# A change to a kernel

A Trainium2 kernel in raw Bass. Each change is traced through the code before it is run; then its result is given, and at the end why.

## The inputs

From the reference program:

~~~python
D_MODEL = 1024
BATCH = 1
SEQ = 256
DEPTH = 1
DEC_BATCH = 1
DEC_SEQ = 64
PAST_LEN = 128
CHUNK = 64
GLA_HEADS = 4
GLA_DK = D_MODEL // 2 // GLA_HEADS
GLA_DV = D_MODEL // GLA_HEADS
GLA_RANK = 16
GLA_GATE_NORM = 16.0
GLA_NORM_EPS = 1e-5
RWKV_HEAD = 64
RWKV_DIM = D_MODEL
RWKV_HEADS = RWKV_DIM // RWKV_HEAD
RWKV_W_RANK = 64
RWKV_A_RANK = 64
RWKV_G_RANK = 128
RWKV_GN_EPS = 64e-5
SSM_INNER = 2 * D_MODEL
SSM_HEADDIM = 64
SSM_HEADS = SSM_INNER // SSM_HEADDIM
SSM_GROUPS = 4
SSM_STATE = 128
SSM_CONV = 4
SSM_CONV_DIM = SSM_INNER + 2 * SSM_GROUPS * SSM_STATE
SSM_NORM_EPS = 1e-5
N_EXPERTS = 64
TOP_K = 8
N_EXPERT_GROUPS = 8
TOPK_GROUPS = 4
D_EXPERT = D_MODEL // 4
D_SHARED = D_EXPERT
ROUTED_SCALE = 2.5
MOE_BLOCK = 256
DN_ALPHA = (2.0 * DEPTH) ** 0.25
DN_BETA = (8.0 * DEPTH) ** -0.25
LN_EPS = 1e-5
N_GATE = 3 * D_MODEL
GLA_PROJ = 2 * GLA_HEADS * GLA_DK + 2 * GLA_HEADS * GLA_DV + GLA_RANK
SSM_PROJ = SSM_INNER + SSM_CONV_DIM + SSM_HEADS
~~~

The reference program's inputs, by name, type and shape:

~~~text
x_prompt: float32 [1, 256, 1024]
x_sample: float32 [1, 64, 1024]
state_gla: float32 [1, 1, 4, 128, 256]
state_rwkv: float32 [1, 1, 16, 64, 64]
state_rwkv_shift: float32 [1, 1, 1, 3328]
state_ssm: float32 [1, 1, 32, 64, 128]
state_ssm_conv: float32 [1, 1, 3, 3072]
ln_in_g: float32 [1024]
ln_in_b: float32 [1024]
w_in: float32 [1, 1024, 14640]
gla_wa2: float32 [1, 16, 512]
gla_ba: float32 [1, 512]
gla_norm_g: float32 [1, 256]
gla_wo: float32 [1, 1024, 1024]
rwkv_mu: float32 [1, 3328]
rwkv_w0: float32 [1, 1024]
rwkv_w2: float32 [1, 64, 1024]
rwkv_a0: float32 [1, 1024]
rwkv_a2: float32 [1, 64, 1024]
rwkv_g2: float32 [1, 128, 1024]
rwkv_k_k: float32 [1, 1024]
rwkv_k_a: float32 [1, 1024]
rwkv_r_k: float32 [1, 16, 64]
rwkv_ln_g: float32 [1, 1024]
rwkv_ln_b: float32 [1, 1024]
rwkv_wo: float32 [1, 1024, 1024]
ssm_conv_w: float32 [1, 4, 3072]
ssm_conv_b: float32 [1, 3072]
ssm_dt_bias: float32 [1, 32]
ssm_a_log: float32 [1, 32]
ssm_d: float32 [1, 32]
ssm_norm_g: float32 [1, 2048]
ssm_wo: float32 [1, 2048, 1024]
w_out: float32 [1, 1024, 1024]
ln1_g: float32 [1, 1024]
ln1_b: float32 [1, 1024]
w_router: float32 [1, 1024, 64]
router_bias: float32 [1, 64]
exp_w1: float32 [1, 64, 1024, 256]
exp_w3: float32 [1, 64, 1024, 256]
exp_w2: float32 [1, 64, 256, 1024]
sh_w1: float32 [1, 1024, 256]
sh_w3: float32 [1, 1024, 256]
sh_w2: float32 [1, 256, 1024]
ln2_g: float32 [1, 1024]
ln2_b: float32 [1, 1024]
~~~

## The kernel

This version passes the check below. Parts that the changes do not touch are left out, as marked.

~~~python
import concourse.bass as bass
from concourse import mybir
from contextlib import ExitStack
FP32 = mybir.dt.float32
I32 = mybir.dt.int32
ALU = mybir.AluOpType
ACT = mybir.ActivationFunctionType
AX = mybir.AxisListType
D = 1024
KT = D // 128
NTOK = 320
TT3 = 3
L = 64
NCH = NTOK // L
# ... lines 15 to 23 left out
NT = 115
# ... lines 25 to 37 left out
NV = 245
C_ID, C_ONE, C_BLK, C_M2, C_ML, C_E, C_RST, C_LH, C_PM, C_SEL, C_TRI, C_IOTA = (
    0, 128, 256, 384, 512, 576, 640, 1152, 1280, 1296, 1328, 1456)
NC = 1456 + NTOK
# ... lines 42 to 50 left out
SLOTS = NTOK * TOPK
# ... lines 52 to 54 left out
def hybrid_layer(nc, io):
    ctx = ExitStack()
    with ctx:
        sems = {}
        def sem(name):
            if name not in sems:
                sems[name] = ctx.enter_context(nc.semaphore(name))
            return sems[name]
        ut = nc.dram_tensor("projected", (NT, 128, NCH, CW), FP32, kind="Internal").ap()
        slots = nc.dram_tensor("expert_rows", (SLOTS, D), FP32, kind="Internal").ap()
        PS = ctx.enter_context(nc.psum_tensor("PS", [128, 8, 512], FP32))
        def sb(name, *shape):
            return ctx.enter_context(nc.sbuf_tensor(name, [128, *shape], FP32))
        CON = sb("constants", NC)
        VEC = sb("feature_vectors", NV)
        HISTS = sb("history", NT, 2, HIST)
        H0 = sb("h0", TT3, D)
        H0T = sb("h0T", KT, NTOK)
        REGION = sb("region", 53100 - (NC + NV + NT * 6 + TT3 * D + KT * NTOK))
        ID, ONE, BLK = (CON[:, c:c + 128] for c in (C_ID, C_ONE, C_BLK))
        M2, ML, E = CON[:, C_M2:C_M2 + 128], CON[:, C_ML:C_ML + 64], CON[:, C_E:C_E + 64]
# ... lines 76 to 82 left out
        def take(*shape):
            n = size(shape)
            v = REGION[:, at[0]:at[0] + n]
            at[0] += n
            return shaped(v, *shape)
        def shaped(v, *shape):
            names = "abcd"[:len(shape)]
            if len(shape) <= 1:
                return v
            return v.rearrange(f"p ({' '.join(names)}) -> p {' '.join(names)}",
                               **{k: s for k, s in zip(names[1:], shape[1:])})
        def vec(a, n, w):
            return VEC[:, a:a + n].unsqueeze(2).to_broadcast([128, n, w])
        def over(ap, n, m, w):
            return ap.unsqueeze(1).to_broadcast([128, n, w])
        def head(ap, h):
            return ap[64 * h:64 * h + 64]
        def half(ap, h):
# ... lines 101 to 106 stand in the diff
        WR = take(RING, KT, 128)
        STG = take(RING, NCH, CW)
        OT = take(32, NTOK)
        mixer_base = at[0]
        USS = take(2, 26, L)
        LOW, GS = take(L), take(L)
        (WS, AS, CS, GP, G, GI, KK, SQ, K2, KA, TA, BQ, BV, YS) = (take(8, L) for _ in range(14))
# ... lines 114 to 120 stand in the diff
        GATE, BVL, RN, ZERO = take(8, L), take(8, L), take(8, L), take(D)
        CV, CVO = take(RING, NCH, L), take(2, 24, HIST)
        assert at[0] <= REGION.shape[1], at[0]
        LORA, G2 = (OT[:, 16:].rearrange("p a b -> p (a b)")[:, k * D:k * D + D] for k in range(2))
# ... lines 125 to 189 left out
            return e.value_load(FLAG[0:1, 0:1], min_val=0, max_val=1)
        LNB = shaped(REGION[:, mixer_base:mixer_base + 2 * D], 2, D)
# ... lines 192 to 197 stand in the diff
            e.drain().then_inc(sem("phase_over"), 1)
            e.wait_ge(sem("phase_over"), ENG * k)
        @block.sync
# ... lines 201 to 210 stand in the diff
                    sp.wait_ge(sem("tile_done"), n - RING + 1)
# ... lines 212 to 219 stand in the diff
            sp.dma_start(G2, io['small_w'][:, 2 * D:3 * D]).then_inc(sem("small_w_in"), 16)
# ... lines 221 to 227 left out
            def chunk_rows(c):
                if c > 1:
                    sp.wait_ge(sem("rw_ops"), c - 1)
                    sp.wait_ge(sem("rw_vtok"), c - 1)
                sp.dma_start(USS[:, c % 2], ut[0:26, :, c, HIST:CW].rearrange("t p w -> p t w")).then_inc(sem(f"rw_us{c % 2}"), 16)
# ... lines 233 to 235 left out
            def state_out(s):
                sp.wait_ge(sem("rw_state"), NPC + 1 + s)
                sp.dma_start(io['out_rwkv'][s], SS).then_inc(sem("state_out"), 16)
                sp.wait_ge(sem("state_out"), 16 * (s + 1))
# ... lines 240 to 245 stand in the diff
                sp.dma_start(io['out_shift'][s], SHO[:, s]).then_inc(sem("last_rows_out"), 16)
# ... lines 247 to 255 left out
            sp.dma_start(SS, io['st_rwkv']).then_inc(sem("state_in"), 16)
# ... lines 257 to 266 left out
            sp.wait_ge(sem("rw_ops"), NCH)
            sp.wait_ge(sem("rw_vtok"), NCH)
# ... lines 269 to 273 left out
            for s in range(2):
                sp.dma_start(io['out_conv'][s], CVO[:, s]).then_inc(sem("last_rows_out"), 16)
# ... lines 276 to 286 left out
            def ssm_out(s):
                sp.wait_ge(sem("ss_state"), (NPC if s == 0 else NCH) + 1)
                sp.dma_start(io['out_ssm'][s], SN).then_inc(sem("state_out"), 16)
# ... lines 290 to 297 left out
            sp.dma_start(SN, io['st_ssm']).then_inc(sem("state_in"), 16)
# ... lines 299 to 302 left out
            sp.dma_start(WA2, io['small_w'][:, 3 * D:3 * D + 512]).then_inc(sem("small_w_in"), 16)
            for i in range(RING):
                sp.wait_ge(sem(f"store_done{i}"), 16 * ((N_G0 + RING - 1 - i) // RING + 1))
            def gla(c):
                sp.wait_ge(sem("rows_free"), c + (NCH + 2))
                sp.dma_start(UA, ut[T_MISC, :, c, HIST:CW]).then_inc(sem("rows_in"), 16)
                sp.wait_ge(sem("gate_silu"), c + NCH)
# ... lines 310 to 312 left out
            def gla_out(s):
                sp.wait_ge(sem("gl_state"), (NPC if s == 0 else NCH) + 1)
                sp.dma_start(io['out_gla'][s], SG).then_inc(sem("state_out"), 16)
# ... lines 316 to 331 left out
                sp.dma_start(LN1[:, k, :], io['lnv'][2 + k:3 + k, :].to_broadcast([128, D])).then_inc(sem("ln_in"), 16)
# ... lines 333 to 358 left out
            sp.dma_start(WRT, io['w_router']).then_inc(sem("router_in"), 16)
            sp.dma_start(RB, io['router_bias'].to_broadcast([128, NE])).then_inc(sem("router_in"), 16)
            sp.wait_ge(sem("merged"), 8)
            sp.dma_start(slot[1][1], io['moe_w'][NE, :, :]).then_inc(sem("shared_in"), 16)
            def up_weights(e, r, i):
                sp.dma_start(W13[r][i], io['moe_w'][e, :, 0:4096]).then_inc(sem(f"weights_in{r}"), 16)
            def down_weights(e, r, i):
                sp.dma_start(W2[r][i], io['moe_w'][e, :, 4096:6144]).then_inc(sem(DOWN_IN[r]), 16)
            for e in (0, 1, 2, 4, 5, 3):
                if e == 4:
                    sp.wait_ge(sem("w_out_done"), TT3)
# ... lines 370 to 373 left out
            for k in range(2):
                sp.dma_start(LN2[:, k, :], io['lnv'][4 + k:5 + k, :].to_broadcast([128, D])).then_inc(sem("ln_in"), 16)
# ... lines 376 to 383 left out
            def rows_in(k):
                t, w = k // 2, 128 if k < 4 else 64
                rows = slots[t * 1024:t * 1024 + w * 8, :].rearrange("(p k) d -> p k d", k=8)
                sp.dma_start(ROWS[k][0:w], rows[:, k % 2 * 4:k % 2 * 4 + 4, :]).then_inc(sem(f"rows_in{k}"), 16)
# ... lines 388 to 393 left out
            rows = slots[2048:SLOTS, :].rearrange("(p k) d -> p k d", k=8)
            for h in range(2):
                sp.dma_start(head(ROWS[4], h), rows[:, 4 * h:4 * h + 4, :]).then_inc(sem("halves_in"), 16)
# ... lines 397 to 410 left out
            for t in range(TT3):
# ... lines 412 to 416 left out
                sp.dma_start(io['out_y'][t, 0:w], ACC[0:w, t, :]).then_inc(sem("y_out"), 16)
            sp.wait_ge(sem("y_out"), 16 * TT3)
        @block.tensor
        def _(pe):
            mm, turned = nc.tensor.matmul, nc.tensor.transpose
            def project(m, i):
                n = m * RING + i
                pe.wait_ge(sem(f"weights_in{i}"), (m + 1) * 16)
                pe.wait_ge(sem("tile_moved"), n + 1)
# ... lines 426 to 455 stand in the diff
                pe.wait_ge(sem("rw_low"), c + 1)
                for j in range(8):
                    for q in range(2):
                        for h in range(2):
# ... lines 460 to 473 stand in the diff
                one = c + 1
                fill(0)
                if c == 0:
                    fill(1)
                    pe.wait_ge(sem("rw_ssc"), 1)
                    values(0)
                    front_bonus(0)
# ... lines 481 to 507 stand in the diff
                        fill(5)
                    if r == 0:
# ... lines 510 to 542 stand in the diff
                pe.wait_ge(sem("rw_copied"), c * 4 + 3)
                mm(bank(3), BLK, YS.rearrange("p a b -> p (a b)"), **full).then_inc(sem("rw_solved"), 1)
# ... lines 545 to 555 stand in the diff
            for n in range(N_S0, N_S0 + HEAD_S // 2):
                project(n // RING, n % RING)
            meet(pe, 2)
            def ssm(c):
# ... lines 560 to 595 left out
                for j in range(16):
                    for h in range(2):
                        last = mm(head(low, h)[:, j], head(XDT, h)[:, j], head(SEG, h)[:, j], **full)
# ... lines 599 to 605 stand in the diff
                        last = mm(w[:, h, 4 * g:4 * g + 4], head(BTM, h)[:, g], head(XET, h)[:, 4 * g:4 * g + 4], **full)
                last.then_inc(sem("state_sums"), 1)
                pe.wait_ge(sem("squares"), one)
                w = bank(5, 4, L, n=256)
# ... lines 610 to 621 left out
            def gla(c):
# ... lines 623 to 626 left out
                pe.wait_ge(sem("rows_in"), one * 32 + 16 * NCH)
# ... lines 628 to 636 left out
                last.then_inc(sem("gl_v"), 1)
# ... lines 638 to 673 left out
                pe.wait_ge(sem("squares"), NCH + one)
# ... lines 675 to 716 left out
            def route(t):
                w = 128 if t < 2 else 64
                pe.wait_ge(sem("h_ready"), TT3 + t + 1)
# ... lines 720 to 726 stand in the diff
            w_out(0)
# ... lines 728 to 734 left out
            for f in (2, 3, 0, 1):
                if f == 0:
                    pe.wait_ge(sem("scores"), TT3)
# ... lines 738 to 759 left out
            pe.wait_ge(sem("shared_free"), TT3 + 2)
# ... lines 761 to 792 left out
            def hidden(n, r, loads):
# ... lines 794 to 796 left out
                for k in range(KT):
                    for i in range(2):
                        last = mm(PS[tiles(i), 2, :], XE[:, k, tiles(i)], W13[r][i][:, k * 512:k * 512 + 512],
# ... lines 800 to 811 stand in the diff
                for h in range(2):
                    for f in range(2):
                        for i in range(2):
                            last = mm(PS[tiles(i), 5 + h, :], HIDT[:, f, tiles(i)],
# ... lines 816 to 853 left out
            with pe.If(more > 0):
                pe.wait_ge(sem("added"), TT3)
# ... lines 856 to 864 left out
        def _(act):
            def a_(out, in_, f, **kw):
                return nc.scalar.activation(out, in_, f, **kw)
            def root(x, asked, n, done):
                act.wait_ge(sem(asked), n)
# ... lines 870 to 880 stand in the diff
            nc.scalar.sem_inc(sem("tile_moved"), 2)
            def move(m, i):
# ... lines 883 to 886 left out
                src = bank(6 + i % 2, NCH, L, n=NTOK)
# ... lines 888 to 914 left out
            def front_decay(c):
                act.wait_ge(sem("rw_wa"), c + 1)
# ... lines 917 to 925 left out
            def rwkv(c, late, ahead):
                def fill(f):
                    move(c * (FILL // RING) + (N_RW + f) // RING, (N_RW + f) % RING)
# ... lines 929 to 948 stand in the diff
                    if r == 0 and late:
                        root(TA, "rw_varc", c, "rw_rstd")
                    if r == 1 and ahead:
# ... lines 952 to 958 stand in the diff
                fill(5)
# ... lines 960 to 981 left out
            nc.scalar.sem_inc(sem("ss_bcs"), 1)
# ... lines 983 to 988 left out
            def ssm(c):
# ... lines 990 to 1013 left out
                act.drain().then_inc(sem("ss_btm"), 1)
# ... lines 1015 to 1029 left out
            def gla(c):
# ... lines 1031 to 1034 left out
                act.wait_ge(sem("rows_in"), one * 32 + 16 * NCH)
                act.wait_ge(sem("gl_out"), one)
                act.wait_ge(sem("softplus_in"), NCH + one)
                a_(LB4, AB4, ACT.Exp, scale=-1.0)
# ... lines 1039 to 1045 stand in the diff
                act.wait_ge(sem("gl_cs"), one)
                a_(EG, CS4, ACT.Exp, scale=1.0 / 16)
                a_(EI, CS4, ACT.Exp, scale=-1.0 / 16)
                a_(EE, EE, ACT.Exp, scale=1.0 / 16)
# ... lines 1050 to 1068 left out
            def route(t):
                w = 128 if t < 2 else 64
                act.wait_ge(sem("h_turned"), TT3 + t + 1)
                a_(H0T[:, :, t * 128:t * 128 + w], banks(2 * t, 2, KT, 128)[:, :, 0:w], ACT.Copy)
                act.drain().then_inc(sem("h0T_ready"), 1)
# ... lines 1074 to 1086 left out
            nc.scalar.sem_inc(sem("x_left"), 1)
            def x_step(n):
                act.wait_ge(sem("x_half"), n + 1)
                a_(XE[:, 0:4], bank(0, 4, 128), ACT.Copy)
                act.drain().then_inc(sem("x_left"), 1)
            def silu_step(n):
                act.wait_ge(sem("hid_done"), n + 1)
# ... lines 1094 to 1100 stand in the diff
                act.wait_ge(sem("pair_done"), n + 1)
                act.wait_ge(sem("rows_out"), n + 1)
                a_(Y[:, p, 512:D], PS[:, 6, :], ACT.Copy, scale=GA[:, p:p + 1])
# ... lines 1104 to 1120 left out
            for t in range(TT3):
                w = 128 if t < 2 else 64
                act.wait_ge(sem("ln_var"), 2 * TT3 + t + 1)
# ... lines 1124 to 1128 left out
                act.drain().then_inc(sem("ln_rstd"), 1)
        @block.vector
        def _(dve):
            def tt(out, a, b, op):
                return dve.tensor_tensor(out, a, b, op)
            def ts(out, a, s1, s2, op0, op1=None):
                return dve.tensor_scalar(out, a, s1, s2, op0, op1) if op1 is not None else \
                    dve.tensor_scalar(out, a, s1, s2, op0)
            def stt(out, a, s, b, op0, op1):
                return dve.scalar_tensor_tensor(out=out, in0=a, scalar=s, in1=b, op0=op0, op1=op1)
            mul, add, sub, mx = ALU.mult, ALU.add, ALU.subtract, ALU.max
            def layer_norm(X, t, g, b, n_ln, BN=BN, MV=MV, RS=RS, w=128, eps=1e-5):
                X, BN, MV, RS, g, b = X[0:w], BN[0:w], MV[0:w], RS[0:w], g[0:w], b[0:w]
                for k in range(2):
                    dve.bn_stats(BN[:, t, k, :], X[:, t, k * 512:k * 512 + 512])
                dve.drain()
                dve.bn_aggr(MV[:, t, :], BN[:, t, :, :].rearrange("p a b -> p (a b)"))
                dve.drain()
                ts(RS[:, t:t + 1], MV[:, t, 1:2], eps, None, add)
                dve.drain()
                dve.reciprocal(RS[:, t:t + 1], RS[:, t:t + 1])
                dve.drain().then_inc(sem("ln_var"), 1)
                dve.wait_ge(sem("ln_rstd"), n_ln)
                ts(X[:, t, :], X[:, t, :], MV[:, t, 0:1], RS[:, t:t + 1], sub, mul)
                dve.drain()
                tt(X[:, t, :], X[:, t, :], g, mul)
                dve.drain()
                tt(X[:, t, :], X[:, t, :], b, add)
                return dve.drain()
# ... lines 1158 to 1168 stand in the diff
                now, out = STG[:, i, :, HIST:CW], CV[:, i]
                dve.wait_ge(sem("tile_moved"), n + 3)
                tt(out, STG[:, i, :, HIST - 1:CW - 1], now, sub)
# ... lines 1172 to 1177 left out
            nc.vector.sem_inc(sem("rw_state"), 1)
            dve.wait_ge(sem("consts_in"), 16)
            b = [bank(k, 8, L) for k in range(6)]
            rows = lambda c, k: USS[:, c % 2, 8 * k:8 * k + 8]
            def convolve(n):
# ... lines 1183 to 1194 left out
                nc.vector.sem_inc(sem(f"store_done{i}"), 16)
            def front_rates(c):
                dve.wait_ge(sem("rw_pre"), 2 * c + 1)
# ... lines 1198 to 1205 stand in the diff
            def front_sums(c):
                dve.wait_ge(sem("rw_sig"), c + 1)
                dve.tensor_tensor_scan(CS.rearrange("p a b -> p (a b)"), CON[:, C_RST:C_RST + 512],
# ... lines 1209 to 1212 left out
            def front_keys(c):
# ... lines 1214 to 1221 left out
                tt(BQ, rows(c, 0), K2, mul)
                dve.drain()
                tt(BQ, BQ, vec(V_RK, 8, L), mul)
# ... lines 1225 to 1231 stand in the diff
            def rwkv(c, late, ahead):
                one = c + 1
                dve.wait_ge(sem("rw_exp"), one)
                stt(AR[:, :, 0, :], KK, -1.0, GP, mul, mul)
# ... lines 1236 to 1241 left out
                dve.wait_ge(sem("rw_scores"), c * 3 + 1)
# ... lines 1243 to 1246 left out
                dve.wait_ge(sem("rw_scores"), c * 3 + 2)
# ... lines 1248 to 1251 left out
                dve.tensor_copy(PTT[:, :, 0, :], SB[:, :, 0, :])
                tt(PTT[:, :, 1, :], SB[:, :, 0, :], over(E, 8, 0, L), add)
# ... lines 1254 to 1275 stand in the diff
                        convolve(N_RW + c * FILL + rd - 1)
                    if rd == 0 and late:
                        late_root()
# ... lines 1279 to 1305 stand in the diff
                dve.wait_ge(sem("rw_solved"), c * 6 + 5)
                stt(YS, b[3], -1.0 / 64, YS, mul, add)
                dve.drain()
                tt(SQ, YS, YS, mul)
# ... lines 1310 to 1320 stand in the diff
                convolve(n)
# ... lines 1322 to 1336 left out
            nc.vector.sem_inc(sem("ss_z_free"), 1)
# ... lines 1338 to 1498 left out
            dve.wait_ge(sem("ln_in"), 64)
# ... lines 1500 to 1512 left out
                nc.vector.sem_inc(sem("h_ready"), 1)
# ... lines 1514 to 1629 left out
                dve.drain().then_inc(sem("hid_ready"), 1)
# ... lines 1631 to 1682 left out
            dve.wait_ge(sem("ln_in"), 96)
            def normed(t, w):
                dve.wait_ge(sem("ln_rstd"), 2 * TT3 + t + 1)
# ... lines 1686 to 1691 left out
            for t in range(TT3):
# ... lines 1693 to 1702 left out
                dve.drain().then_inc(sem("ln_var"), 1)
                if t:
                    normed(t - 1, 128)
# ... lines 1706 to 1714 stand in the diff
                pool.drain()
                ptt(SQ, KK, KK, mul)
# ... lines 1717 to 1765 left out
            def scatter(m, p, n):
                pool.wait_ge(sem("y_left"), n + 2)
                pool.wait_ge(sem("y_right"), n + 2)
                nc.gpsimd.sem_inc(sem("rows_taken"), 1)
# ... lines 1770 to 1773 left out
                nc.gpsimd.sem_inc(sem("rows_out"), 1)
# ... lines 1775 to 1778 left out
            for k in range(4):
                pool.wait_ge(sem(f"rows_in{k}"), 16)
                sum_rows(pool, k, slice(SHARE[k], D)).then_inc(sem("rows_summed"), 1)
            pool.wait_ge(sem("halves_in"), 32)
            fold_rows(pool, ROWS[4][:, :, SHARE[4]:D]).then_inc(sem("rows_summed"), 1)
            with pool.If(more > 0):
                pool.wait_ge(sem("tokens"), TT3)
                nc.gpsimd.sem_inc(sem("rows_out"), 2)
# ... lines 1787 to 1896 left out
def kernel(**inputs):
# ... lines 1898 to 1903 left out
    io = {k: nc.dram_tensor(k, v.shape, _mybir.dt.from_np(v.dtype), kind="ExternalInput").ap() for k, v in a.items()}
    for n, s in _OUTS:
        io['out_' + n] = nc.dram_tensor('out_' + n, s, _mybir.dt.float32, kind="ExternalOutput").ap()
# ... lines 1907 to 1919 left out
~~~

## The check

Each version is built for the chip and then run in the instruction-level simulator with its race detector on. The run must end, and the outputs must be finite and agree with the reference within bounds. A version can fail by a data race, a semaphore race, a deadlock, NaN or inf, wrong values, a read of memory that it has not written, or a refusal by the build. The simulator fills memory that was never written with NaN and refuses most reads of bytes that still belong to an earlier tile. The race detector takes semaphore waits and drains, with what follows from them, as order. Queue order serves between TensorE's matmuls and transposes, except in the row-tile case below; on another engine it does not order a compute instruction's write after an earlier compute instruction's read, whatever the distance. It also counts as data races, when nothing orders them, two engines on one PSUM bank and 32-partition quadrant, reads included; two matmuls from different row tiles of one tiling mode into one bank and quadrant; and two Pool instructions in which different Q7 cores both read or both write the same 16 partitions, the cores being counted from each operand's start partition. A wait on an engine's compute instruction covers its earlier compute instructions. Most reads of SBUF or PSUM bytes last written under another tensor's name are refused, padding included.

## Change 1, to the kernel above

~~~diff
--- before.py
+++ after.py
@@ -101,6 +101,12 @@
             return ap[64 * h:64 * h + 64, :, 64 * h:64 * h + 64]
         def bank(b, *shape, n=512):
             return shaped(PS[:, b, 0:n], *shape)
+        def split(b, o=0):
+            return lambda j: shaped(PS[:, b + j // 4, o:o + 256], 4, L)[:, j % 4]
+        def pair(b, o=0):
+            return PS[:, b:b + 2, o:o + 256]
+        def in_two(ap):
+            return ap.rearrange("p (a b) c -> p a (b c)", a=2)
         def banks(b, k, *shape):
             v = PS[:, b:b + k, :].rearrange("p b n -> p (b n)")
             return shaped(v, *shape)
@@ -114,7 +120,7 @@
         AR = take(8, 2, L)
         BIN, KIN, BTOK, KTOK, TT = (take(8, L) for _ in range(5))
         VS, XS, SAS, SS = (take(8, L) for _ in range(4))
-        PSK = take(2, 8, L)
+        PSK, PSI = take(2, 8, L), take(2, 8, L)
         SB, SK = take(8, 2, L), take(8, 2, L)
         PTT = take(8, 2, L)
         SHO, GLAST, GSL = take(2, 26), take(8), take(L)
@@ -192,6 +198,9 @@
         BN = shaped(REGION[:, mixer_base + 2 * D:mixer_base + 2 * D + 36], 3, 2, 6)
         MV = shaped(REGION[:, mixer_base + 2 * D + 36:mixer_base + 2 * D + 42], 3, 2)
         RS = REGION[:, mixer_base + 2 * D + 42:mixer_base + 2 * D + 45]
+        GBR = REGION[0:16, mixer_base + 2 * D + 48:mixer_base + 2 * D + 176]
+        GB = REGION[:, mixer_base + 2 * D + 176:mixer_base + 2 * D + 192]
+        EVICTED = 2 * TT3 - 1
         block = ctx.enter_context(nc.Block())
         ENG = 4
         def meet(e, k):
@@ -201,10 +210,9 @@
         def _(sp):
             x = io['x'].rearrange("t p d -> p t d")
             sp.dma_start(H0[:, 0, :], x[:, 0, :]).then_inc(sem("x_first"), 16)
-            for k in range(2):
-                sp.dma_start(LNB[:, k, :], io['lnv'][k:k + 1, :].to_broadcast([128, D])).then_inc(sem("ln_in"), 16)
+            sp.dma_start(ID, io['consts'][:, C_ID:C_ID + 128]).then_inc(sem("ident_in"), 16)
+            sp.dma_start(GBR, io['lnv'][0:2, :].rearrange("r (k f) -> (r k) f", f=128)).then_inc(sem("ident_in"), 16)
             sp.dma_start(H0[:, 1:, :], x[:, 1:, :]).then_inc(sem("x_rest"), 16)
-            sp.dma_start(CON[:, :], io['consts']).then_inc(sem("consts_in"), 16)
             def weights(m, i, first=False):
                 n = m * RING + i
                 if not first:
@@ -212,8 +220,11 @@
                 sp.dma_start(WR[:, i, :, :], io['w_in'][n, :, :, :]).then_inc(sem(f"weights_in{i}"), 16)
             for i in range(RING):
                 weights(0, i, first=True)
+            sp.dma_start(CON[:, 128:], io['consts'][:, 128:]).then_inc(sem("consts_in"), 16)
             sp.dma_start(VEC[:, :], io['vecs']).then_inc(sem("vectors_in"), 16)
             sp.dma_start(HISTS[:, :, :, :], io['hist']).then_inc(sem("vectors_in"), 16)
+            for k in range(2):
+                sp.dma_start(LNB[:, k, :], io['lnv'][k:k + 1, :].to_broadcast([128, D])).then_inc(sem("ln_in"), 16)
             for k in range(2):
                 sp.dma_start(LORA[64 * k:64 * k + 64], io['small_w'][64 * k:64 * k + 64, k * D:k * D + D]
                              ).then_inc(sem("small_w_in"), 16)
@@ -240,6 +251,7 @@
             def clear_rows(c):
                 for a in range(7 * c, min(7 * c + 7, SLOTS // 128)):
                     sp.dma_start(slots[a * 128:a * 128 + 128, :], ZERO).then_inc(sem("slots_zero"), 16)
+            sp.wait_ge(sem("h_kept"), 1)
             chunk_rows(0)
             sp.wait_ge(sem("zeroed"), 1)
             for s in range(2):
@@ -426,30 +438,34 @@
                 for k in range(KT):
                     last = mm(PS[:, 6 + i % 2, 0:NTOK], WR[:, i, k, :], H0T[:, k, :], start=(k == 0), stop=(k == KT - 1))
                 last.then_inc(sem("tile_done"), 1)
-            pe.wait_ge(sem("consts_in"), 16)
+            pe.wait_ge(sem("ident_in"), 32)
+            turned(PS[:, 6, 0:16], GBR, ID[0:16, 0:16]).then_inc(sem("affine_turned"), 1)
             for t in range(TT3):
                 w = 128 if t < 2 else 64
                 pe.wait_ge(sem("h_ready"), t + 1)
                 for k in range(KT):
                     last = turned(bank(2 * t + k // 4, 4, 128)[:, k % 4], H0[:, t, k * 128:k * 128 + 128], ID)
                 last.then_inc(sem("h_turned"), 1)
-            pe.wait_ge(sem("h0T_ready"), TT3)
+            pe.wait_ge(sem("h0T_ready"), EVICTED)
+            pe.wait_ge(sem("consts_in"), 16)
             with pe.Fori(0, PRE // RING) as m:
                 for i in range(RING):
                     project(m, i)
             meet(pe, 1)
             pe.wait_ge(sem("small_w_in"), 48)
             full = dict(start=True, stop=True)
-            def heads(out, lhs, rhs, **kw):
-                for j in range(8):
-                    for h in range(2):
-                        last = mm(head(out(j), h), head(lhs(j), h), head(rhs(j), h), **kw)
+            def heads(out, lhs, rhs, across, **kw):
+                for a in range(4):
+                    for j in (a, 4 + a):
+                        for x in range(2):
+                            last = mm(head(out(j), 1 - x if across and j > 3 else x), head(lhs(j), x), head(rhs(j), x), **kw)
                 return last
-            def heads_onto(out, lhs, rhs, first, end):
-                for j in range(8):
-                    for h in range(2):
-                        last = mm(head(out(j), h), head(lhs(j), h), head(rhs(j), h), start=first and j == 0, stop=end,
-                                  skip_group_check=True)
+            def heads_onto(out, lhs, rhs, across, first, end):
+                for a in range(4):
+                    for j in (a, 4 + a):
+                        for x in range(2):
+                            last = mm(head(out(j), 1 - x if across and j > 3 else x), head(lhs(j), x), head(rhs(j), x),
+                                      start=first and a == 0, stop=end, skip_group_check=True)
                 return last
             b = [bank(k, 8, L) for k in range(6)]
             def front_lora(c):
@@ -460,14 +476,16 @@
                             o = j * 128 + 64 * (h ^ q)
                             last = mm(head(b[2 + h][:, j], h ^ q), LORA[64 * h:64 * h + 64, o:o + 64], head(LOW, h), **full)
                 last.then_inc(sem("rw_pre"), 1)
+            def front_norms(c):
                 pe.wait_ge(sem("rw_sq"), c + 1)
-                mm(bank(5), BLK, SQ.rearrange("p a b -> p (a b)"), **full).then_inc(sem("rw_pre"), 1)
+                pe.wait_ge(sem("rw_wa"), c + 1)
+                mm(bank(2), BLK, SQ.rearrange("p a b -> p (a b)"), **full).then_inc(sem("rw_pre"), 1)
             def front_bonus(c):
                 pe.wait_ge(sem("rw_bq"), c + 1)
-                mm(bank(3), BLK, BQ.rearrange("p a b -> p (a b)"), **full).then_inc(sem("rw_bonus"), 1)
+                mm(bank(5 if c else 3), BLK, BQ.rearrange("p a b -> p (a b)"), **full).then_inc(sem("rw_bonus"), 1)
             def values(c):
                 pe.wait_ge(sem(f"rw_us{c % 2}"), c // 2 * 16 + 16)
-                heads(lambda j: b[5][:, j], lambda j: USS[:, c % 2, 16 + j], lambda j: E, **full).then_inc(sem("rw_vtok"), 1)
+                heads(split(4), lambda j: USS[:, c % 2, 16 + j], lambda j: E, True, **full).then_inc(sem("rw_vtok"), 1)
             def rwkv(c, ahead):
                 def fill(f):
                     project(c * (FILL // RING) + (N_RW + f) // RING, (N_RW + f) % RING)
@@ -481,27 +499,33 @@
                 pe.wait_ge(sem("rw_ops"), one)
                 w = banks(0, 2, 8, 2, L)
                 for u, lhs in ((w, BIN), (banks(2, 2, 8, 2, L), KIN)):
-                    heads(lambda j: u[:, j], lambda j: lhs[:, j], lambda j: AR[:, j], **full).then_inc(sem("rw_scores"), 1)
+                    heads(lambda j: u[:, j], lambda j: lhs[:, j], lambda j: AR[:, j], True, **full).then_inc(sem("rw_scores"), 1)
                 if c > 0:
                     fill(1)
                 pe.wait_ge(sem("rw_masked"), c * 2 + 1)
-                heads(lambda j: b[4][:, j], lambda j: SB[:, j, 0], lambda j: E, **full).then_inc(sem("rw_scores"), 1)
+                pe.wait_ge(sem("ss_btm"), one)
+                heads(split(4), lambda j: SB[:, j, 0], lambda j: E, False, **full).then_inc(sem("rw_scores"), 1)
                 pe.wait_ge(sem("rw_masked"), c * 2 + 2)
-                heads(lambda j: b[2][:, j], lambda j: BIN[:, j], lambda j: E, **full)
-                heads(lambda j: b[3][:, j], lambda j: KIN[:, j], lambda j: E, **full).then_inc(sem("rw_bktok"), 1)
+                heads(split(2), lambda j: BIN[:, j], lambda j: E, True, **full)
+                heads(split(2, 256), lambda j: KIN[:, j], lambda j: E, True, **full).then_inc(sem("rw_bktok"), 1)
                 for r in range(6):
                     pe.wait_ge(sem("rw_psk"), c * 6 + (r + 1))
                     if r == 0:
-                        pe.wait_ge(sem("rw_lv"), c * 6 + 1)
+                        pe.wait_ge(sem("rw_lv"), one)
                     elif r < 5:
                         pe.wait_ge(sem("rw_lva"), c * 4 + r)
                     if r < 5:
-                        heads(lambda j: b[4][:, j], lambda j: PTT[:, j, 0], lambda j: PSK[:, r % 2, j],
+                        heads(split(4), lambda j: PTT[:, j, 0], lambda j: PSK[:, r % 2, j], r > 0,
                               **full).then_inc(sem("rw_power"), 1)
-                    pe.wait_ge(sem("rw_lv"), c * 6 + (r + 1))
-                    cols = slice(0, 1) if r == 0 else slice(0, 2) if r < 4 else slice(1, 2)
-                    heads(lambda j: w[:, j, cols], lambda j: PSK[:, r % 2, j], lambda j: PTT[:, j, cols],
-                          **full).then_inc(sem("rw_inverse"), 1)
+                    if r > 1:
+                        pe.wait_ge(sem("hidt_ready"), c * 4 + (r - 1))
+                    if r < 4:
+                        heads(lambda j: w[:, j, 0], lambda j: PSK[:, r % 2, j], lambda j: PTT[:, j, 0], r > 0,
+                              **full).then_inc(sem("hid_turned"), 1)
+                    if r > 0:
+                        pe.wait_ge(sem("hid_ready"), c * 5 + r)
+                        heads(lambda j: w[:, j, 1], lambda j: PSI[:, r % 2, j], lambda j: PTT[:, j, 1], True,
+                              **full).then_inc(sem("rw_inverse"), 1)
                     if r < 3:
                         fill(2 + r)
                     if r == 4:
@@ -510,33 +534,32 @@
                         pe.wait_ge(sem("rw_tok"), one)
                         if ahead:
                             front_lora(c + 1)
+                    if r == 2 and ahead:
+                        front_norms(c + 1)
                     if r == 3:
-                        if ahead:
-                            pe.wait_ge(sem("rw_ssc"), c + 2)
                         for j in range(8):
                             for q in range(2):
                                 o = j * 128 + 64 * q
-                                last = mm(head(b[5][:, j], q), G2[:, o:o + 64], GSL, **full)
+                                last = mm(head(b[3][:, j], q), G2[:, o:o + 64], GSL, **full)
                         last.then_inc(sem("rw_gate"), 1)
+                heads_onto(split(4), lambda j: SK[:, j, 0], lambda j: VS[:, j], True, True, False).then_inc(sem("gl_v"), 1)
                 pe.wait_ge(sem("rw_gated"), one)
                 pe.wait_ge(sem("rw_state"), one)
                 if c == NPC:
                     pe.wait_ge(sem("state_in"), 16)
-                heads_onto(lambda j: b[5][:, j], lambda j: SK[:, j, 0], lambda j: VS[:, j], True, False)
-                heads_onto(lambda j: b[5][:, j], lambda j: AR[:, j, 0], lambda j: SS[:, j], False, True
-                           ).then_inc(sem("rw_solved"), 1)
+                pe.wait_ge(sem("gl_v"), c * 2 + 1)
+                heads_onto(split(4), lambda j: AR[:, j, 0], lambda j: SS[:, j], False, False, True).then_inc(sem("rw_solved"), 1)
                 pe.wait_ge(sem("rw_tt"), one)
-                heads_onto(lambda j: b[0][:, j], lambda j: SS[:, j], lambda j: AR[:, j, 1], True, False)
-                heads_onto(lambda j: b[0][:, j], lambda j: VS[:, j], lambda j: SK[:, j, 1], False, False)
+                heads_onto(split(0), lambda j: SS[:, j], lambda j: AR[:, j, 1], False, True, False).then_inc(sem("gl_v"), 1)
                 pe.wait_ge(sem("rw_copied"), c * 4 + 1)
-                heads(lambda j: b[4][:, j], lambda j: TT[:, j], lambda j: XS[:, j], **full).then_inc(sem("rw_solved"), 1)
-                heads_onto(lambda j: b[2][:, j], lambda j: KTOK[:, j], lambda j: VS[:, j], True, False)
+                heads(split(4), lambda j: TT[:, j], lambda j: XS[:, j], True, **full).then_inc(sem("rw_solved"), 1)
+                heads_onto(split(2), lambda j: KTOK[:, j], lambda j: VS[:, j], True, True, False)
                 fill(6)
+                pe.wait_ge(sem("gl_v"), c * 2 + 2)
+                heads_onto(split(0), lambda j: VS[:, j], lambda j: SK[:, j, 1], True, False, False)
                 pe.wait_ge(sem("rw_copied"), c * 4 + 2)
-                heads_onto(lambda j: b[2][:, j], lambda j: BTOK[:, j], lambda j: SAS[:, j], False, True
-                           ).then_inc(sem("rw_solved"), 1)
-                heads_onto(lambda j: b[0][:, j], lambda j: SAS[:, j], lambda j: SB[:, j, 1], False, True
-                           ).then_inc(sem("rw_solved"), 1)
+                heads_onto(split(2), lambda j: BTOK[:, j], lambda j: SAS[:, j], True, False, True).then_inc(sem("rw_solved"), 1)
+                heads_onto(split(0), lambda j: SAS[:, j], lambda j: SB[:, j, 1], True, False, True).then_inc(sem("rw_solved"), 1)
                 if ahead:
                     front_bonus(c + 1)
                 fill(7)
@@ -545,11 +568,12 @@
                 if ahead:
                     values(c + 1)
                 pe.wait_ge(sem("rw_copied"), c * 4 + 4)
-                mm(bank(4), BLK, SQ.rearrange("p a b -> p (a b)"), **full).then_inc(sem("rw_solved"), 1)
+                mm(bank(2), BLK, SQ.rearrange("p a b -> p (a b)"), **full).then_inc(sem("rw_solved"), 1)
             for n in range(PRE, N_RW):
                 project(n // RING, n % RING)
                 if n == PRE + 1:
                     front_lora(0)
+                    front_norms(0)
             for c in range(NPC):
                 rwkv(c, True)
             rwkv(NPC, False)
@@ -599,7 +623,7 @@
                 last.then_inc(sem("mixed"), 1)
                 fill(2)
                 pe.wait_ge(sem("ss_yr"), one)
-                pe.wait_ge(sem("ss_btm"), one)
+                pe.wait_ge(sem("ss_btm"), NCH + one)
                 w = banks(0, 4, 2, 16, L)
                 for g in range(4):
                     for h in range(2):
@@ -720,7 +744,7 @@
                 for k in range(KT):
                     last = turned(bank(2 * t + k // 4, 4, 128)[:, k % 4], H0[:, t, k * 128:k * 128 + 128], ID)
                 last.then_inc(sem("h_turned"), 1)
-                pe.wait_ge(sem("h0T_ready"), TT3 + t + 1)
+                pe.wait_ge(sem("h0T_ready"), EVICTED + t + 1)
                 for k in range(KT):
                     last = mm(PS[0:w, 2 * t, 0:NE], H0T[:, k, t * 128:t * 128 + w], WRT[:, k, :], start=(k == 0), stop=(k == KT - 1))
                 last.then_inc(sem("logits"), 1)
@@ -800,12 +824,12 @@
                                   start=(k == 0), stop=(k == KT - 1))
                 last.then_inc(sem("hid_done"), 1)
             def turn(n):
-                pe.wait_ge(sem("hid_ready"), n + 1)
+                pe.wait_ge(sem("hid_ready"), n + (5 * NCH + 1))
                 for f in range(2):
                     last = turned(PS[:, 3, f * 128:f * 128 + 128], HID[:, f * 128:f * 128 + 128], ID)
                 last.then_inc(sem("hid_turned"), 1)
             def down(n, r, loads):
-                pe.wait_ge(sem("hidt_ready"), n + 1)
+                pe.wait_ge(sem("hidt_ready"), n + (4 * NCH + 1))
                 pe.wait_ge(sem(DOWN_IN[r]), loads * 32 + DOWN_BASE[r])
                 pe.wait_ge(sem("y_left"), n + 1)
                 pe.wait_ge(sem("y_right"), n + 1)
@@ -870,11 +894,14 @@
                 a_(x, x, ACT.Sqrt)
                 act.drain().then_inc(sem(done), 1)
             for t in range(TT3):
+                root(RS[:, t:t + 1], "ln_var", t + 1, "ln_rstd")
+            for t in range(TT3):
                 w = 128 if t < 2 else 64
-                root(RS[:, t:t + 1], "ln_var", t + 1, "ln_rstd")
                 act.wait_ge(sem("h_turned"), t + 1)
-                src = banks(2 * t, 2, KT, 128)
-                a_(H0T[:, :, t * 128:t * 128 + w], src[:, :, 0:w], ACT.Copy).then_inc(sem("h0T_ready"), 1)
+                for k in range(KT if t == 0 else KT // 2):
+                    a_(H0T[:, k, t * 128:t * 128 + w], banks(2 * t, 2, KT, 128)[:, k, 0:w], ACT.Identity,
+                       scale=GB[:, k:k + 1], bias=GB[:, KT + k:KT + k + 1])
+                act.drain().then_inc(sem("h0T_ready"), 1)
             act.wait_ge(sem("vectors_in"), 32)
             for i in range(RING):
                 nc.scalar.sem_inc(sem(f"store_done{i}"), 16)
@@ -929,20 +956,26 @@
                 one, w = c + 1, banks(0, 2, 8, 2, L)
                 a_(GSL, GS, ACT.Copy)
                 act.wait_ge(sem("rw_vtok"), one)
-                a_(VS, b[5], ACT.Copy)
+                a_(in_two(VS), pair(4), ACT.Copy)
+                act.drain().then_inc(sem("ss_btm"), 1)
                 fill(0)
                 fill(1)
                 act.wait_ge(sem("rw_bktok"), one)
-                a_(BTOK, b[2], ACT.Copy)
-                a_(KTOK, b[3], ACT.Copy)
+                a_(in_two(BTOK), pair(2), ACT.Copy)
+                a_(in_two(KTOK), pair(2, 256), ACT.Copy)
                 act.drain().then_inc(sem("rw_tok"), 1)
-                for r in range(4):
-                    act.wait_ge(sem("rw_inverse"), c * 6 + (r + 1))
-                    a_(PTT[:, :, 0, :], w[:, :, 0], ACT.Copy)
-                    act.drain().then_inc(sem("rw_lva"), 1)
+                for r in range(5):
+                    if r < 4:
+                        act.wait_ge(sem("hid_turned"), c * 4 + (r + 1))
+                        a_(PTT[:, :, 0, :], w[:, :, 0], ACT.Copy)
+                        act.drain().then_inc(sem("rw_lva"), 1)
+                    if r > 0:
+                        act.wait_ge(sem("rw_inverse"), c * 5 + r)
+                        a_(PTT[:, :, 1, :], w[:, :, 1], ACT.Copy)
+                        act.drain().then_inc(sem("hidt_ready"), 1)
                     if r == 0 and ahead:
                         front_low(c + 1)
-                    if r == 2 and ahead:
+                    if r == 3 and ahead:
                         root(RN, "rw_ssc", c + 2, "rw_rn")
                     if r < 3:
                         fill(2 + r)
@@ -952,7 +985,7 @@
                         front_decay(c + 1)
                 act.wait_ge(sem("rw_late"), one)
                 act.wait_ge(sem("rw_gate"), one)
-                a_(GATE, b[5], ACT.Copy)
+                a_(GATE, b[3], ACT.Copy)
                 act.drain().then_inc(sem("rw_gated"), 1)
                 if ahead:
                     front_exp(c + 1)
@@ -1039,7 +1072,7 @@
                 act.drain()
                 a_(LB4, LB4, ACT.Ln, bias=1.0)
                 act.drain().then_inc(sem("softplus_out"), 1)
-                act.wait_ge(sem("gl_v"), one)
+                act.wait_ge(sem("gl_v"), 2 * NCH + one)
                 a_(VT, bank(1, 4, 128), ACT.Copy)
                 act.drain().then_inc(sem("gl_vt"), 1)
                 fill(0)
@@ -1094,7 +1127,7 @@
                 a_(SIL, PS[:, 2, 0:256], ACT.Silu)
                 act.drain().then_inc(sem("silu_ready"), 1)
             def turn_step(n):
-                act.wait_ge(sem("hid_turned"), n + 1)
+                act.wait_ge(sem("hid_turned"), n + (4 * NCH + 1))
                 a_(HIDT, bank(3, 2, 128, n=256), ACT.Copy)
                 act.drain().then_inc(sem("hidt_ready"), 1)
             def y_step(n, p):
@@ -1158,11 +1191,41 @@
             dve.memset(SS, 0.0)
             dve.memset(ZERO, 0.0)
             dve.drain().then_inc(sem("zeroed"), 1)
-            dve.wait_ge(sem("ln_in"), 32)
-            for t in range(TT3):
-                if t < 2:
-                    dve.wait_ge(sem("x_rest" if t else "x_first"), 16)
-                layer_norm(H0, t, LNB[:, 0, :], LNB[:, 1, :], t + 1).then_inc(sem("h_ready"), 1)
+            def spread(t):
+                w = 128 if t < 2 else 64
+                for k in range(2):
+                    dve.bn_stats(BN[0:w, t, k, :], H0[0:w, t, k * 512:k * 512 + 512])
+                dve.drain()
+                dve.bn_aggr(MV[0:w, t, :], BN[0:w, t, :, :].rearrange("p a b -> p (a b)"))
+                dve.drain()
+                ts(RS[0:w, t:t + 1], MV[0:w, t, 1:2], 1e-5, None, add)
+                dve.drain()
+                dve.reciprocal(RS[0:w, t:t + 1], RS[0:w, t:t + 1])
+                dve.drain().then_inc(sem("ln_var"), 1)
+            def centred(t):
+                w = 128 if t < 2 else 64
+                dve.wait_ge(sem("ln_rstd"), t + 1)
+                ts(H0[0:w, t, :], H0[0:w, t, :], MV[0:w, t, 0:1], RS[0:w, t:t + 1], sub, mul)
+                dve.drain().then_inc(sem("h_ready"), 1)
+            dve.memset(RS, 1.0)
+            dve.drain()
+            dve.wait_ge(sem("x_first"), 16)
+            spread(0)
+            dve.wait_ge(sem("x_rest"), 16)
+            spread(1)
+            dve.wait_ge(sem("affine_turned"), 1)
+            dve.tensor_copy(GB, PS[:, 6, 0:16])
+            centred(0)
+            spread(2)
+            centred(1)
+            centred(2)
+            for t in range(1, TT3):
+                w = 128 if t < 2 else 64
+                dve.wait_ge(sem("h_turned"), t + 1)
+                for k in range(KT // 2, KT):
+                    ts(H0T[:, k, t * 128:t * 128 + w], banks(2 * t, 2, KT, 128)[:, k, 0:w], GB[:, k:k + 1],
+                       GB[:, KT + k:KT + k + 1], mul, add)
+                dve.drain().then_inc(sem("h0T_ready"), 1)
             dve.wait_ge(sem("vectors_in"), 32)
             def shift(n):
                 i = n % RING
@@ -1198,8 +1261,9 @@
                 tt(WS, b[2], vec(V_W0, 8, L), add)
                 tt(AS, b[3], vec(V_A0, 8, L), add)
                 dve.drain().then_inc(sem("rw_wa"), 1)
+            def front_norms(c):
                 dve.wait_ge(sem("rw_pre"), 2 * c + 2)
-                ts(RN, b[5], 1e-24, None, mx)
+                ts(RN, b[2], 1e-24, None, mx)
                 dve.drain()
                 dve.reciprocal(RN, RN)
                 dve.drain().then_inc(sem("rw_ssc"), 1)
@@ -1225,7 +1289,7 @@
                 dve.drain().then_inc(sem("rw_bq"), 1)
             def front_bonus(c):
                 dve.wait_ge(sem("rw_bonus"), c + 1)
-                tt(BV, b[3], rows(c, 2), mul)
+                tt(BV, b[5 if c else 3], rows(c, 2), mul)
             def late_root():
                 dve.reciprocal(TA, TA)
                 dve.drain().then_inc(sem("rw_varc"), 1)
@@ -1254,22 +1318,19 @@
                 dve.drain().then_inc(sem("rw_lv"), 1)
                 dve.wait_ge(sem("rw_scores"), c * 3 + 3)
                 w = banks(0, 2, 8, 2, L)
-                dve.tensor_copy(PSK[:, 0], b[4])
+                dve.tensor_copy(in_two(PSK[:, 0]), pair(4))
                 dve.drain().then_inc(sem("rw_psk"), 1)
                 if c > 0:
                     convolve(N_RW + c * FILL - 1)
                 for rd in range(5):
+                    i = (rd + 1) % 2
                     dve.wait_ge(sem("rw_power"), c * 5 + (rd + 1))
-                    dve.tensor_copy(PSK[:, (rd + 1) % 2], b[4])
+                    if rd > 1:
+                        dve.wait_ge(sem("rw_inverse"), c * 5 + (rd - 1))
+                    dve.tensor_copy(in_two(PSK[:, i]), pair(4))
                     dve.drain().then_inc(sem("rw_psk"), 1)
-                    dve.wait_ge(sem("rw_inverse"), c * 6 + (rd + 1))
-                    if rd:
-                        if rd < 4:
-                            dve.wait_ge(sem("rw_lva"), c * 4 + (rd + 1))
-                        tt(PTT[:, :, 1, :], PTT[:, :, 1, :], w[:, :, 1], add)
-                        dve.drain().then_inc(sem("rw_lv"), 1)
-                    else:
-                        nc.vector.sem_inc(sem("rw_lv"), 1)
+                    tt(PSI[:, i], PSK[:, i], over(E, 8, 0, L), add)
+                    dve.drain().then_inc(sem("hid_ready"), 1)
                     if rd == 0:
                         convolve(N_RW + c * FILL)
                     elif rd > 1:
@@ -1279,27 +1340,29 @@
                     if rd == 1 and ahead:
                         front_rates(c + 1)
                     if rd == 2 and ahead:
+                        front_norms(c + 1)
+                    if rd == 3 and ahead:
                         front_sums(c + 1)
-                dve.wait_ge(sem("rw_inverse"), c * 6 + 6)
-                tt(TT, w[:, :, 1], PTT[:, :, 1, :], add)
+                dve.wait_ge(sem("rw_inverse"), c * 5 + 5)
+                dve.tensor_copy(TT, w[:, :, 1])
                 dve.drain().then_inc(sem("rw_tt"), 1)
                 dve.wait_ge(sem("rw_solved"), c * 6 + 1)
-                dve.tensor_copy(XS, b[5])
+                dve.tensor_copy(in_two(XS), pair(4))
                 dve.drain().then_inc(sem("rw_copied"), 1)
                 dve.wait_ge(sem("rw_solved"), c * 6 + 2)
-                dve.tensor_copy(SAS, b[4])
+                dve.tensor_copy(in_two(SAS), pair(4))
                 dve.drain().then_inc(sem("rw_copied"), 1)
                 if ahead:
                     front_keys(c + 1)
                 for f in (4, 5):
                     convolve(N_RW + c * FILL + f)
                 dve.wait_ge(sem("rw_solved"), c * 6 + 3)
-                tt(SS, SS, b[2], add)
+                tt(in_two(SS), in_two(SS), pair(2), add)
                 dve.drain()
                 tt(SS, SS, GLAST.unsqueeze(2).to_broadcast([128, 8, L]), mul)
                 dve.drain().then_inc(sem("rw_state"), 1)
                 dve.wait_ge(sem("rw_solved"), c * 6 + 4)
-                dve.tensor_copy(YS, b[0])
+                dve.tensor_copy(in_two(YS), pair(0))
                 if ahead:
                     front_bonus(c + 1)
                 dve.drain().then_inc(sem("rw_copied"), 1)
@@ -1310,11 +1373,12 @@
                 dve.drain().then_inc(sem("rw_copied"), 1)
                 convolve(N_RW + c * FILL + 6)
                 dve.wait_ge(sem("rw_solved"), c * 6 + 6)
-                ts(TA, b[4], 1.0 / 64, 64e-5, mul, add)
+                ts(TA, b[2], 1.0 / 64, 64e-5, mul, add)
                 dve.drain()
             for n in range(PRE - 1, PRE + 2):
                 convolve(n)
             front_rates(0)
+            front_norms(0)
             front_sums(0)
             front_keys(0)
             for n in range(PRE + 2, N_RW):
@@ -1706,9 +1770,17 @@
             normed(2, 64)
         @block.gpsimd
         def _(pool):
+            ptt, mul, add, sub = pool.tensor_tensor, ALU.mult, ALU.add, ALU.subtract
+            pool.wait_ge(sem("h0T_ready"), EVICTED)
+            pool.wait_ge(sem("ln_in"), 32)
+            for k, op in ((0, mul), (1, add)):
+                for t in range(TT3):
+                    w = 128 if t < 2 else 64
+                    ptt(H0[0:w, t, :], H0[0:w, t, :], LNB[0:w, k, :], op)
+                pool.drain()
+            nc.gpsimd.sem_inc(sem("h_kept"), 1)
             meet(pool, 1)
             nc.gpsimd.sem_inc(sem("rows_free"), 1)
-            ptt, mul, add, sub = pool.tensor_tensor, ALU.mult, ALU.add, ALU.subtract
             def front_squares(c):
                 pool.wait_ge(sem(f"rw_us{c % 2}"), c // 2 * 16 + 16)
                 ptt(KK, USS[:, c % 2, 8:16], vec(V_KK, 8, L), mul)
~~~

### Trace

1. Hunks in order.
- Helpers `split`, `pair`, `in_two` spread eight 64-column blocks over two banks.
- `PSI` is added to REGION. `GBR`, `GB` and `EVICTED = 5` are new.
- SP: `ID` and `GBR` arrive on `ident_in`, the remaining constants and LNB load later, and `h_kept` precedes `chunk_rows(0)`.
- PE start: an affine transpose into bank 6, then the wait `h0T_ready >= 5`.
- `heads`/`heads_onto` gain `across`. Norms move to bank 2, bonus to bank 5 for c > 0, and values to banks 4/5.
- PE inverse loop: columns 0 of `w` go out under `hid_turned`, columns 1 under `rw_inverse`, with new waits on `hidt_ready` and `hid_ready`.
- PE tail: `gl_v` separates accumulation passes, and the gate goes to bank 3. Later counts of `ss_btm`, `h0T_ready`, `hid_ready`, `hidt_ready`, `hid_turned` and `gl_v` shift.
- ACT: affine eviction, two copies per round, gate from bank 3.
- DVE: `spread`/`centred`, second half of the evictions, PSI, and TT as a copy.
- Pool: gain and bias on H0, then `h_kept`.

2. Start phase. Is every new operand written before use? GBR is 16 rows from `(r k) f`, so row k holds gain block k and row 8+k bias block k. PE waits `ident_in >= 32`, both DMAs. The output `PS[:, 6, 0:16]` suits a [16,128] input with `ID[0:16, 0:16]`. DVE waits `affine_turned`, copies GB, and drains in `centred(0)` before `h_ready`. ACT reads GB only after `h_turned`, which follows `h_ready`.

3. Do ACT and DVE share a bank while evicting H0T? For t = 0 ACT takes all 8 blocks. For t = 1 ACT reads k 0..3 (bank 2) and DVE k 4..7 (bank 3); for t = 2 these are banks 4 and 5. The increments are 3 + 2 = 5 = EVICTED, so `project` follows every eviction, and bank 6 was read by DVE before that.

4. Can USS overwrite GB or LNB early? GB ends at mixer_base + 2240 and USS spans 3328 floats from mixer_base. `chunk_rows(0)` now waits `h_kept`, which Pool raises after `h0T_ready >= 5`, `ln_in >= 32` and drained H0 updates. That closes it. Pool's mul and add passes are separated by `pool.drain()`.

5. RS: `dve.memset(RS, 1.0)` and a drain fill rows 64..127 of column 2, so ACT's full-height root reads written bytes. The columns touched at one time differ.

6. Does the layout stay consistent under `across`? Take j > 3, with natural N and swapped S. BIN and AR are N, so SB and SK become S. The transpose of SB with False gives PSK[0] = S.
- Round 0 (False) leaves power and PTT0 at S. Round 1 (True) gives N, round 2 S, round 3 N, round 4 S for the power.
- The inverse column starts S and goes N, S, N, S, N over r = 1..5, so TT is N.
- XS: SK and VS (S, True) give N, and AR and SS (N, False) give N. SAS is S. The BTOK, KTOK and state sums are N. All sums agree.

7. Row tiles in one bank and quadrant: XS first uses True, then False. In bank 5, partitions 0..63, row tile 1 then row tile 0. Between them stands `pe.wait_ge(sem("gl_v"), c * 2 + 1)`, attached to the first pass. Y has the same shape with `c * 2 + 2`. With start at a = 0, each of the four bank-and-half regions is cleared once, and the other columns then find clear bits. Sound.

8. Semaphore counts. `hid_turned` rises for r = 0..3, 4 per chunk. `rw_inverse` rises for r = 1..5, 5 per chunk. ACT raises `hidt_ready` for r = 1..4, 4 per chunk, and DVE raises `hid_ready` 5 per chunk. At c = 0, r = 5 needs `hidt_ready >= 4` and `hid_ready >= 5`, both reachable. The later offsets `4 * NCH + 1` and `5 * NCH + 1` fit.

9. Banks of `w` in the rounds. `w = banks(0, 2, 8, 2, L)`: j 0..3 lie in bank 0 and j 4..7 in bank 1, each block holding columns 0 (64 floats) and then columns 1 (64 floats). Both parts of each j therefore share a bank and all its quadrants.
- c = 0, r = 0: PE writes columns 0 and raises `hid_turned` to 1. ACT copies `w[:, :, 0]` and raises `rw_lva` to 1. PE at r = 1 waits `rw_lva >= 1` before writing again. Ordered.

10. r = 1, c = 0: PE issues the columns-0 matmuls (`hid_turned` = 2), waits only `hid_ready >= 1`, then writes `w[:, j, 1]` in banks 0 and 1. ACT waits `hid_turned >= 2` and runs `a_(PTT[:, :, 0, :], w[:, :, 0], ACT.Copy)` on banks 0 and 1. Does anything order this copy before the inverse matmuls?
- `hid_ready` 1 comes from DVE at rd = 0, after `rw_power >= 1` and the two PSK/PSI writes. It depends on nothing in ACT's round-1 copy, which itself needs a later PE instruction.
- In the other direction, ACT waits `hid_turned`, attached to the matmuls before the inverse ones, so the copy does not wait for the inverse either; its `rw_inverse >= 1` wait comes after that copy.
- The guard `pe.wait_ge(sem("hidt_ready"), ...)` applies only for r > 1 and stands before the columns-0 matmuls, covering the previous round.

So the ACT read and the PE writes of banks 0 and 1 are unordered. Disjoint columns do not help: the Trainium skill's PSUM page says collisions are per bank and quadrant, whatever the address.

11. Does a middle trip repeat it? r = 2: PE waits `rw_lva >= 2` and `hidt_ready >= 1`, writes columns 0, then columns 1 after `hid_ready >= 2`, while ACT's copy on `hid_turned >= 3` is open. r = 3 is the same. r = 4 and r = 5 have no columns-0 copy: at r = 4 `rw_lva >= 4` orders the last one, and r = 5 waits `hidt_ready >= 4`.

12. The old form had one `rw_inverse` increment for both column groups, and DVE waited `rw_lva` before reading the same banks. Neither protection covers the split matmuls.

13. Remaining places. Norms in bank 2 follow `rw_tok` and `rw_wa`. The gate in bank 3 is read before `rw_gated`, ahead of the state sums. Bonus in bank 5 follows `rw_copied` c*4+2. Values follow `rw_copied` c*4+3, which DVE raises after reading the bonus. No second fault was found in the printed lines.

14. Weighing: layout, counts and start phase hold. The unordered pair at c = 0, r = 1 exists on every schedule, since no wait joins ACT's copy to the following inverse matmuls. The race detector should report a PSUM bank conflict on banks 0/1 between TensorE and ScalarE, ahead of any value comparison.

Verdict before the run: it fails with a data race (chance of passing: 5 in 100).

### Result

The version failed with a data race.

~~~text
PsumBankConflict: PSUM bank conflict (core 0): Activation READ(PS) and the earlier PE WRITE(PS) both use PSUM bank 0, partitions 0-31, and nothing orders them: the earlier instruction is PE instruction #544 and engine Activation is only synchronized with PE instructions through #531.
Prior Instruction I-1377 :  PE Matmult out=[dt.float32@PS_set+448:[[4096, 64], [1, 64]]] in=[dt.float32@region_set+36476:[[44757, 64], [1, 64]], dt.float32@region_set+33660:[[44757, 64], [1, 64]]] start_tensor_calc=True stop_tensor_calc=True tile_size=(64, 64) tile_position=(0, 0) 
Current Instruction I-8924 : ACT Activation wait:S[hid_turned]>=2 out=[dt.float32@region_set+36028:[[44757, 128], [128, 8], [1, 64]]] in=[dt.float32@PS_set:[[4096, 128], [128, 8], [1, 64]], 0, 1, 0] func=ActivationFunctionType.Copy 
~~~

## Trying a fix

Step 10 found it: the PE write at `PS_set+448` is bank 0, block 3, columns 1, unordered with the Activation copy under `hid_turned>=2`. The new wait on `rw_lva` holds each columns-1 pass behind that copy, also in step 11's rounds 2 and 3.

~~~diff
--- before.py
+++ after.py
@@ -525,4 +525,5 @@
                     if r > 0:
                         pe.wait_ge(sem("hid_ready"), c * 5 + r)
+                        pe.wait_ge(sem("rw_lva"), c * 4 + min(r + 1, 4))
                         heads(lambda j: w[:, j, 1], lambda j: PSI[:, r % 2, j], lambda j: PTT[:, j, 1], True,
                               **full).then_inc(sem("rw_inverse"), 1)
~~~

ACT raises `rw_lva` after the drained columns-0 copy, which needs only the `hid_turned` matmuls already issued, so the new wait orders the banks without a cycle. ACT's round-1 `front_decay` needs DVE work that PE's round-1 power matmuls feed, ahead of the wait. No count or allocation changes. The remaining risk is a second fault hidden behind the first, in the start phase, the tail or left-out lines. Chance of passing: 82 in 100.

The patched version passed the check.

The pass confirms that one wait on `rw_lva` orders the accesses in the simulator; the patched version was not run on a chip. The patch cures the fault and keeps the split, but gives up the overlap of ACT's columns-0 copy with the columns-1 matmuls. At r = 4 and 5 the wait adds nothing. The forecast's "needs only the `hid_turned` matmuls" is too narrow: round 2's copy also follows ACT's `rw_inverse` wait. The bodies of `front_low` and `move` are left out or printed in part, so that the new wait makes no deadlock rests on the run as well as on the printed lines.

## Why change 1 failed

The deciding rule comes from the check and the PSUM page of the Trainium skill: two engines on one bank and quadrant must be ordered, and disjoint columns do not help. Before the change, ACT's copy waited for an increment that stood after both column groups, and the next round's matmuls waited for `rw_lv`.

On a chip the results can be wrong if the accesses overlap: the page reports, as measured, `PSUM_COLLISION`, status 1004 and mostly wrong data for colliding readers. This kernel on a chip: not run.

The trace in hindsight. The forecast before the run was right. Steps 10 and 11 decided it, on step 9's layout, and they hold. Step 12 names the old protection rightly. Step 6's "The BTOK, KTOK and state sums are N" holds for the sums alone: the tiles BTOK and KTOK, made from N operands with True, are S, like VS and SAS, and so their products are N. Step 6's "SB and SK become S" rests partly on left-out mask lines. Step 1's "two copies per round" holds for ACT's rounds 1 to 3 only: round 0 has just the columns-0 copy and round 4 just the columns-1 copy. The patched version differs from the failing one by a single wait, so its pass bears out, for the simulator, that the places of steps 2 to 8 and step 13 hold no fault; it settles nothing about a chip. The trace named no second fault, and none showed.

To carry over. When a change splits one completion increment into two for matmul groups that share PSUM banks, check that the reader released by the first increment is ordered against the second group's writes by bank and quadrant, not by column.
